# A change to a kernel

A Trainium2 kernel in raw Bass. Each change is traced through the code before it is run; then its result is given, and at the end why.

## The inputs

From the reference program:

~~~python
D_MODEL = 2048
BATCH = 1
SEQ = 256
DEPTH = 2
N_MIXERS = 4
EPS = 1e-6
SSM_D_INNER = 2 * D_MODEL
SSM_HEAD_DIM = 64
SSM_N_HEADS = SSM_D_INNER // SSM_HEAD_DIM
SSM_N_GROUPS = 8
SSM_HEADS_PER_GROUP = SSM_N_HEADS // SSM_N_GROUPS
SSM_D_STATE = 128
SSM_CONV = 4
SSM_CHUNK = 128
SSM_CONV_DIM = SSM_D_INNER + 2 * SSM_N_GROUPS * SSM_D_STATE
SSM_IN_DIM = SSM_D_INNER + SSM_CONV_DIM + SSM_N_HEADS
NSA_N_HEADS = 16
NSA_HEAD_DIM = D_MODEL // NSA_N_HEADS
NSA_KV_GROUPS = 4
NSA_HEADS_PER_GROUP = NSA_N_HEADS // NSA_KV_GROUPS
NSA_KV_DIM = NSA_KV_GROUPS * NSA_HEAD_DIM
NSA_CMP_STRIDE = 16
NSA_CMP_BLOCK = 2 * NSA_CMP_STRIDE
NSA_CMP_HIDDEN = 256
NSA_SEL_BLOCK = 64
NSA_TOP_N = 16
NSA_WINDOW = 512
NSA_Q_BLOCK = 32
NSA_IN_DIM = NSA_N_HEADS * NSA_HEAD_DIM + 6 * NSA_KV_DIM + 3 * NSA_N_HEADS
NSA_FORCE = 1e4
GDN_QK_HEADS = 16
GDN_V_HEADS = 32
GDN_HEAD_DIM = 128
GDN_KEY_DIM = GDN_QK_HEADS * GDN_HEAD_DIM
GDN_VAL_DIM = GDN_V_HEADS * GDN_HEAD_DIM
GDN_CONV = 4
~~~

The reference program's inputs, by name, type and shape:

~~~text
x: float32 [1, 256, 2048]
mix_norm: float32 [2, 2048]
ffn_norm: float32 [2, 2048]
ssm_w_in: float32 [1, 2048, 10304]
ssm_conv_w: float32 [1, 4, 6144]
ssm_conv_b: float32 [1, 6144]
ssm_dt_bias: float32 [1, 64]
ssm_a_log: float32 [1, 64]
ssm_d: float32 [1, 64]
ssm_norm: float32 [1, 4096]
ssm_w_out: float32 [1, 4096, 2048]
nsa_w_in: float32 [1, 2048, 5168]
nsa_q_norm: float32 [1, 128]
nsa_k_norm: float32 [1, 128]
nsa_cmp_pos: float32 [1, 32, 128]
nsa_cmp_k_w1: float32 [1, 4096, 256]
nsa_cmp_k_w2: float32 [1, 256, 128]
nsa_cmp_v_w1: float32 [1, 4096, 256]
nsa_cmp_v_w2: float32 [1, 256, 128]
nsa_w_out: float32 [1, 2048, 2048]
gdn_w_in: float32 [0, 2048, 12352]
gdn_conv_w: float32 [0, 4, 8192]
gdn_a_log: float32 [0, 32]
gdn_dt_bias: float32 [0, 32]
gdn_norm: float32 [0, 128]
gdn_w_out: float32 [0, 4096, 2048]
sgu_w_in: float32 [0, 2048, 8192]
sgu_norm: float32 [0, 4096]
sgu_w_s: float32 [0, 16, 128, 128]
sgu_b_s: float32 [0, 16, 128]
sgu_w_out: float32 [0, 4096, 2048]
ffn_w_gu: float32 [2, 2048, 11264]
ffn_conv_w: float32 [2, 3, 5632]
ffn_conv_b: float32 [2, 5632]
ffn_w_down: float32 [2, 5632, 2048]
~~~

## The kernel

This version passes the check below. Parts that the changes do not touch are left out, as marked.

~~~python
from contextlib import ExitStack
import numpy as np
import concourse.bass as bass
from concourse import mybir
P = 128
T = 256
L = 128
D_TILES = 2048 // P
RING = 4
UNIT = 8
EPS = 1e-6
GROUPS = 8
GH = 8
HD = 64
XT_G = 4
# ... lines 16 to 19 left out
HPG = 4
NCMP = T // 16 - 1
CMP_L = 32
CMP_N = 2 * KVG * NCMP
CMP_PAD = T - CMP_N
# ... lines 25 to 34 left out
for _name, _n in (("mix_norm", 2 * D_TILES), ("ffn_norm", 2 * D_TILES), ("ssm_conv_w", 6 * GROUPS * 4),
                  ("ssm_conv_b", 6 * GROUPS), ("ssm_d", S_TILES), ("ssm_norm", S_TILES),
                  ("ffn_conv_w", 2 * FFN_TILES * 3), ("ffn_conv_b", 2 * FFN_TILES), ("q_norm", 1),
                  ("k_norm", 1), ("pos", CMP_L)):
    CONST[_name] = _at
# ... lines 40 to 46 stand in the diff
        self.cuts = UNITS_OF[blocks]
        self.units = tiles * len(self.cuts)
        self.per_body = per_body
        self.body = per_body * len(self.cuts)
# ... lines 51 to 63 stand in the diff
    last = None
# ... lines 65 to 74 stand in the diff
    ctx = ExitStack()
    with ctx:
        def sb(name, shape, dt=F32, on=None):
            return (on or ctx).enter_context(nc.sbuf_tensor(name, shape, dt))
        def sem(name):
# ... lines 80 to 83 left out
        resid = sb("resid", [P, D_TILES, T])
        xn = sb("xn", [P, D_TILES, 2 * T], F32R)
# ... lines 86 to 89 left out
        cross = sb("cross", [P, 2, T])
# ... lines 91 to 121 left out
        with ExitStack() as st:
            with ExitStack() as st2:
                cin = [sb(f"cin{i}", [P, CMP_L * CMP_N + CMP_PAD], F32R, st2) for i in range(2)]
            o_nsa = sb("o_nsa", [P, D_TILES, 2 * T], F32R, st)
            kv = sb("kv", [P, 24, T], F32, st)
            q = sb("q", [P, D_TILES, T], F32, st)
# ... lines 128 to 151 left out
            kdiag = q[:, 0:8].rearrange("p a t -> p (a t)").rearrange("p (n k) -> p n k", k=L)
            keys = [kv[:, a:a + 2].rearrange("p a t -> p (a t)") for a in (8, 10, 16, 18)]
            krc = sb("krc", [P, KVG * NCMP], F32, st)
            q_st, qsq = q[:, 0:HPG], q[:, HPG:2 * HPG]
            prs = [pr2[:, 0], pr2[:, 1], q[:, 13:16].rearrange("p a t -> p (a t)").rearrange("p (b n) -> p b n", b=2)]
# ... lines 157 to 163 stand in the diff
        unit_rounded = sem("unit_rounded")
        unit_split = sem("unit_split")
        unit_used = sem("unit_used")
        cross_copied = sem("cross_copied")
        tile_out = sem("tile_out")
# ... lines 169 to 176 left out
        norm_y, xn_rounded, xn_ready = sem("norm_y"), sem("xn_rounded"), sem("xn_ready")
        raw_sum = sem("raw_sum")
# ... lines 179 to 206 left out
        def loop(eng, first, n, body):
            if n > first:
                body(first)
            if n - first == 2:
                body(first + 1)
            elif n - first > 2:
                with eng.Fori(first + 1, n) as i:
                    body(i)
        def bodies(eng, p, body):
            loop(eng, 0, p.n - 1, lambda i: body(i, (p.sizes * 3)[RING:]))
# ... lines 217 to 226 stand in the diff
            return cst[:, bass.ds(m + at, 1)]
        def is_body(i, n):
            return isinstance(i, int) and i == n
        def q_bodies(eng, body, attend):
            body(0)
# ... lines 232 to 238 left out
        def _(sp):
            def load(p):
                def body(i):
                    for v in range(p.body):
                        w = p.unit0 + v + i * p.body
# ... lines 244 to 250 stand in the diff
                loop(sp, 0, p.n, body)
            for c in range(4):
                sp.dma_start(resid[:, 4 * c:4 * c + 4], x_in[:, 4 * c:4 * c + 4]).then_inc(x_landed[c], 16)
            for name in order:
                load(ph[name])
            p = ph["down1"]
            def store(m):
                sp.wait_ge(tile_out, p.tile0 + 1 + m)
                sp.dma_start(out[:, m], resid[:, m]).then_inc(out_stored, 16)
            loop(sp, 0, D_TILES, store)
            sp.wait_ge(out_stored, 16 * D_TILES)
        @block.scalar
        def _(act):
            act.dma_start(cst[:], consts_in).then_inc(consts_landed, 16)
            act.dma_start(hc[:], head_in).then_inc(consts_landed, 16)
            def round_unit(c, n, i=0, step=0):
                if not n:
                    return
                w, slot = c + i * step, c % RING
                act.wait_ge(raw_landed[slot], (c // RING + 1) * 16 + i * (step * 16 // RING))
                if c >= RING:
                    act.wait_ge(unit_used, w - RING + 1)
# ... lines 273 to 283 stand in the diff
            def stream_norm(n, scratch):
                act.wait_ge(ssum_done, n + 1)
                act.activation(rstd[:], ps[2][:, 0:T], ACT.Sqrt, scale=1.0 / (D_TILES * P), bias=eps[:, 0:1]).then_inc(std_ready, 1)
                for k in range(4):
                    act.wait_ge(norm_y, 4 * n + k + 1)
                    act.activation(xn[:, 4 * k:4 * k + 4, 0:T], scratch[k % 2][:], ACT.Copy).then_inc(xn_rounded, 1)
# ... lines 290 to 294 left out
            def dt_body(i, nxt):
                p = ph["dt"]
                round_unit(p.unit0 + RING, nxt[0])
                round_unit(p.unit0 + RING + 1, nxt[1])
                take_cross(p, 0, 0)
                act.activation(hc[:, 1:2], hc[:, 1:2], ACT.Exp).then_inc(a_exp, 1)
                act.wait_ge(tile_out, 1)
# ... lines 302 to 305 left out
            def conv_first(p, g, k, c):
                n = 6 * g + c
                act.wait_ge(tile_out, p.tile0 + k + 1 + g * p.per_body)
                act.wait_ge(conv_act, n)
                act.activation(cv[:], xpad[:, 3:3 + T], ACT.Identity, scale=cst[:, bass.ds(n * 4 + (CONST["ssm_conv_w"] + 3), 1)],
                               bias=cst[:, bass.ds(n + CONST["ssm_conv_b"], 1)]).then_inc(conv_begun, 1)
            def conv_silu(g, c):
                dst = xf[:, c] if c < XT_G else bc[:, c - XT_G]
# ... lines 314 to 319 left out
                act.activation(dst, cv[:], ACT.Silu).then_inc(conv_act, 1)
            def z_silu(g, t):
                act.wait_ge(tile_out, ph["ssm"].tile0 + 7 + t + g * ph["ssm"].per_body)
                act.activation(sz[:, t], sz[:, t], ACT.Silu).then_inc(z_act, 1)
            def scan_sbt(g):
                act.wait_ge(turned, g + 1)
                act.activation(sbt[:], ps[4][:, 0:3 * L], ACT.Copy).then_inc(sbt_ready, 1)
# ... lines 327 to 330 left out
            def scan_decay(g, half):
                act.wait_ge(cum_masked, g + 1)
                for h in DECAY_HEADS[half]:
                    for c in range(2):
                        last = act.activation(wcum[:, h, c], wcum[:, h, c], ACT.Exp, bias=tk[:, 2 + c, bass.ds(g * GH + h, 1)])
                last.then_inc(decay_ready, 1)
            def scan_state(g):
                act.wait_ge(state_done, g + 1)
                act.activation(xw[:], ps[4][:], ACT.Copy).then_inc(state_ready, 1)
# ... lines 340 to 345 left out
            def scan_round(g):
                act.wait_ge(yn_ready, g + 1)
                act.activation(y_ssm[:, bass.ds(g * XT_G, XT_G), 0:T], yz[:], ACT.Copy).then_inc(y_rounded, 1)
            def ssm_body(g, nxt, scan=True):
                p = ph["ssm"]
                for v in range(p.body):
                    k = v // 2
                    round_unit(p.unit0 + RING + v, nxt[v], g, p.body)
# ... lines 354 to 357 left out
                    if v % 2:
                        take_cross(p, g, k)
                        if 1 <= k <= 6:
                            conv_silu(g, k - 1)
                    elif k >= 7:
# ... lines 363 to 367 left out
                    elif v == 10:
                        act.wait_ge(cum_ready, 2)
                        act.activation(wcum[0:HEADS, 6], wcum[0:HEADS, 5], ACT.Copy, scale=-1.0).then_inc(ncum_ready, 1)
                        act.activation(wcum[0:HEADS, 7, 0], wcum[0:HEADS, 5, 0], ACT.Exp, scale=-1.0,
                                       bias=wcum[0:HEADS, 5, 0, L - 1:L]).then_inc(wend_ready, 1)
                    elif v == 14:
                        act.wait_ge(tk_formed, 1)
                        act.activation(tk[:], ps[3][:, 0:5 * HEADS].rearrange("p (a h) -> p a h", a=5), ACT.Copy).then_inc(tk_ready, 1)
# ... lines 376 to 382 left out
            end = p.unit0 + p.units - p.body + RING
            ssm_body(p.n - 1, unit_sizes[end:end + p.body])
# ... lines 385 to 389 left out
            def weighted(n, m, p):
                act.wait_ge(tile_out, p.tile0 + 1 + m)
                act.activation(xn[:, bass.ds(m, 1), 0:T], resid[:, bass.ds(m, 1)], ACT.Copy, scale=norm_weight(n, m)).then_inc(xn_rounded, 1)
            def out_tiles(p, n):
                def body(i, nxt):
                    for v in range(p.body):
# ... lines 396 to 405 stand in the diff
                if n < 4:
                    weighted(n, D_TILES - 1, p)
# ... lines 408 to 420 stand in the diff
                                           scale=cst[:, bass.ds(j * 3 + (CONST["ffn_conv_w"] + 3 * l * FFN_TILES + 2), 1)],
                                           bias=cst[:, bass.ds(j + (CONST["ffn_conv_b"] + l * FFN_TILES), 1)]).then_inc(gconv_begun, 1)
                        if v == 3:
                            act.wait_ge(gtap, jj * 2 + 2)
                            act.wait_ge(h_formed, jj)
                            act.activation(gact[:], gcv[:], ACT.Silu).then_inc(gate_act, 1)
                        if v == 3:
                            take_cross(p_gu, j, 1)
                            act.wait_ge(h_formed, jj + 1)
                            act.activation(hid[:, bass.ds(j, 1), 0:T], up[:].rearrange("p (o t) -> p o t", o=1), ACT.Copy).then_inc(hid_rounded, 1)
                bodies(act, p_gu, body)
                out_tiles(p_down, 2 + 2 * l)
# ... lines 433 to 452 stand in the diff
                               cin_f[i].rearrange("p l g n -> p l (g n)"), ACT.Copy).then_inc(cin_rounded, 1)
            p = ph["kvs"]
            def kvs_body(i, nxt):
                for v in range(4):
                    round_unit(p.unit0 + RING + v, nxt[v], i, 4)
                    if v % 2:
                        take_cross(p, i, v // 2)
                    if is_body(i, 0) and v == 3:
                        cin_round(0)
                    if is_body(i, p.n - 1) and v == 0:
# ... lines 463 to 465 left out
            end = p.unit0 + RING
            for v in range(p.body):
                round_unit(end + v, unit_sizes[end + v])
                if v % 4 == 3:
                    k = v // 4
                    take_cross(p, 0, k, KVG * NCMP)
                    act.wait_ge(tile_out, p.tile0 + k + 1)
                    act.activation(chid[:, k], chid[:, k], ACT.Silu).then_inc(chid_ready, 1)
                if v <= 3:
                    n = v
                    act.wait_ge(cin_ready, 2)
                    act.wait_ge(tile_out, ph["kvs"].tile0 + 16)
                    act.activation(ksq[n], keys[n], ACT.Square).then_inc(ksq_ready, 1)
                if 5 <= v <= 8:
                    g = v - 5
                    act.wait_ge(vt_done, g + 1)
                    act.activation(kvt[:, g].rearrange("p a d -> p (a d)"), ps[2 + g][:], ACT.Copy).then_inc(vt_ready, 1)
# ... lines 483 to 494 left out
            def pt0_copy(G, h):
                act.wait_ge(turned_p, G * HPG + (h + 1))
                act.activation(pts[h % 2][:, 0, 0:3 * L], ps[6][:, 0:3 * L], ACT.Copy)
                act.activation(pts[h % 2][0:NCMP, 0, 3 * L:4 * L], ps[6][0:NCMP, 3 * L:4 * L], ACT.Copy).then_inc(pt0_ready, 1)
            def o_round(G, h):
                act.wait_ge(o_done, G * HPG + (h + 1))
                act.activation(o_nsa[:, bass.ds(G * HPG + h, 1), 0:T], ps[4 + h % 2][:, 0:T].rearrange("p (o t) -> p o t", o=1),
                               ACT.Copy).then_inc(o_rounded, 1)
# ... lines 503 to 516 left out
            def q_body(g):
                p = ph["q"]
                for v in range(p.body):
                    round_unit(p.unit0 + RING + v, UNIT, g, p.body)
                    if v % 2:
                        take_cross(p, g, v // 2)
                    if not is_body(g, 0):
                        attend(g - 1, v)
                    elif v == 1:
                        act.wait_ge(kcmp_done, 1)
                        act.activation(kcsq, ps[6][:, 0:KVG * NCMP], ACT.Square).then_inc(ksq_ready, 1)
                    elif v == 3:
                        act.wait_ge(kss_done, 2)
                        act.activation(krc[:], ps[6][:, P:P + KVG * NCMP], ACT.Sqrt, scale=1.0 / P,
                                       bias=eps[:, 0:1]).then_inc(kstd_ready, 1)
            q_bodies(act, q_body, attend)
            out_tiles(ph["nsa_out"], 3)
            ffn(1, ph["gu1"], ph["down1"])
# ... lines 535 to 546 stand in the diff
                for at in range(0, len(slots), 2):
                    pair = slots[at:at + 2]
                    for kb, cols in pair:
                        pe.matmul(acc[:, 0:2 * n], w_hi[:, slot, cols], x[:, kb, 0:2 * n], start=(kb == 0), stop=False)
                    for kb, cols in pair:
# ... lines 552 to 558 stand in the diff
                n = KVG * NCMP
                for b in range(UNIT):
                    kb = (v % 4) * UNIT + b
                    hi, lo = w_hi[:, slot, b * P:(b + 1) * P], w_lo[:, slot, b * P:(b + 1) * P]
                    xs = x[:, kb * CMP_N:kb * CMP_N + T]
                    wide = T if kb else T + n
                    if kb:
                        pe.matmul(acc[:, n:n + T], lo, xs, start=False, stop=False)
                    mm = pe.matmul(acc[:, 0:wide], hi, x[:, kb * CMP_N:kb * CMP_N + wide], start=(kb == 0), stop=(kb == p.blocks - 1))
                    if kb == 0:
                        mm = pe.matmul(acc[:, n:n + T], lo, xs, start=False, stop=False)
                mm.then_inc(unit_used, 1)
            def stream_norm(n):
# ... lines 572 to 582 stand in the diff
                    for v in range(p.body):
                        gemm_unit(p, i, v, x, n)
                loop(pe, first, p.n, body)
            pe.wait_ge(ones_set, 1)
            for c in range(4):
# ... lines 588 to 591 left out
            gemm_first(0, ph["dt"])
            pe.wait_ge(ident_set, 1)
            def turn_dt():
                pe.wait_ge(ncum_ready, 1)
                pe.wait_ge(wend_ready, 1)
                for a, src in enumerate((wcum[0:HEADS, 4, 0], wcum[0:HEADS, 4, 1], wcum[0:HEADS, 6, 0], wcum[0:HEADS, 6, 1],
# ... lines 598 to 600 left out
            def scan_turn(g):
# ... lines 602 to 606 left out
                for c in range(2):
                    cut = slice(c * L, (c + 1) * L)
                    for t in range(XT_G):
                        pe.transpose(ps[2 + c][:, t * P:(t + 1) * P], xf[:, t, cut], ident[:])
                    pe.matmul(ps[4][:, cut], bc[:, 0, cut], bc[:, 1, cut], start=True, stop=True)
# ... lines 612 to 632 left out
            def ssm_body(g, scan=True):
                for v in range(p.body):
                    gemm_unit(p, g, v, xn)
# ... lines 636 to 639 left out
                    elif v == 12:
# ... lines 641 to 650 left out
                for at, stage in ((0, scan_turn), (3, scan_state), (6, scan_y), (8, scan_sumsq)):
                    if at == v:
                        stage(GROUPS - 1)
            gemm(p, y_ssm, first=1)
            def ffn(l, p_gu, p_down):
# ... lines 656 to 669 stand in the diff
                    pe.wait_ge(cin_ready, v // 8 + 1)
                cmp_unit(ph["cmp"], v)
                if 2 <= v <= 5:
                    g = v - 2
                    pe.wait_ge(tile_out, ph["kvs"].tile0 + 16)
                    for a in range(4):
                        tile = (12, 20)[a // 2] + g
                        mm = pe.transpose(ps[2 + g][:, a * P:(a + 1) * P], kv[:, tile, (a % 2) * L:(a % 2 + 1) * L], ident[:])
# ... lines 678 to 705 left out
            kvf = kv[:].rearrange("p a t -> p (a t)")
# ... lines 707 to 714 left out
            def scores(G, h):
                pe.wait_ge(masked, G * HPG + h)
                pe.wait_ge(tile_out, ph["q"].tile0 + HPG + G * HPG)
                for b in range(2):
                    s = ps[2 + b]
                    key0 = (G + (8 + 8 * b)) * T
                    pe.matmul(s[:, 0:L], q_st[:, h, 0:L], kvf[:, bass.ds(key0, L)], start=True, stop=True)
                    pe.matmul(s[:, L:3 * L], q_st[:, h, L:T], kvf[:, bass.ds(key0, T)], start=True, stop=True)
                for c in range(2):
                    mm = pe.matmul(ps[2][:, 3 * L + c * NCMP:3 * L + (c + 1) * NCMP], q_st[:, h, c * L:(c + 1) * L],
                                   kcn[:, bass.ds(G * NCMP, NCMP)], start=True, stop=True)
# ... lines 726 to 736 left out
            def outputs(G, h):
# ... lines 738 to 741 left out
                if not isinstance(G, int) or G * HPG + h >= 2:
# ... lines 743 to 758 left out
            def q_body(g):
                if is_body(g, 1):
                    pe.wait_ge(k_ready, 5)
                for v in range(ph["q"].body):
                    gemm_unit(ph["q"], g, v, xn)
                    if not is_body(g, 0):
                        attend(g - 1, v)
                    elif v == 0:
                        compressed()
                    elif v == 2:
                        pe.wait_ge(ksq_ready, 5)
                        pe.matmul(ps[6][:, P:P + KVG * NCMP], ones[:], kcsq, start=True, stop=True).then_inc(kss_done, 1)
                    elif v == 3:
# ... lines 772 to 778 left out
            pe.wait_ge(o_ready, D_TILES)
            for v in range(2, ph["nsa_out"].body):
                gemm_unit(ph["nsa_out"], 0, v, o_nsa)
            gemm(ph["nsa_out"], o_nsa, first=1)
            ffn(1, ph["gu1"], ph["down1"])
        @block.vector
        def _(dve):
            TT, TS, STT = dve.tensor_tensor, dve.tensor_scalar, dve.scalar_tensor_tensor
            def split_unit(c, n, i=0, step=0):
                if not n:
                    return
                w, slot = c + i * step, c % RING
                dve.wait_ge(unit_rounded, w + 1)
# ... lines 792 to 798 stand in the diff
                    TT(dst, dst, rstd[:] if len(dst.shape) == 2 else rstd[:].unsqueeze(1), ALU.mult).then_inc(tile_out, 1)
                else:
                    summed.then_inc(tile_out, 1)
            def stream_rstd(n):
# ... lines 803 to 805 left out
            def stream_norm(n, scratch):
# ... lines 807 to 810 left out
                def rest(k):
                    dve.wait_ge(xn_rounded, 4 * n + k + 1)
                    TT(xn[:, 4 * k:4 * k + 4, T:2 * T], scratch[k % 2][:], xn[:, 4 * k:4 * k + 4, 0:T].bitcast(F32), ALU.subtract).then_inc(xn_ready, 1)
                for k in range(4):
                    if k == 2:
                        dve.wait_ge(xn_ready, 4 * n + 2)
                    for c in range(4):
                        m = 4 * k + c
                        last = STT(scratch[k % 2][:, c], resid[:, m], col(name, n // 2 * D_TILES + m), rstd[:], ALU.mult, ALU.mult)
# ... lines 820 to 826 left out
            for c in range(4):
                x = resid[:, 4 * c:4 * c + 4].rearrange("p a t -> p (a t)")
                dve.wait_ge(x_landed[c], 16)
                TT(xsq[c], x, x, ALU.mult).then_inc(xsq_ready, 1)
# ... lines 831 to 834 left out
            def dt_body(i, nxt):
                p = ph["dt"]
                split_unit(p.unit0 + RING, nxt[0])
                split_unit(p.unit0 + RING + 1, nxt[1])
                dve.wait_ge(cross_copied, 1)
                STT(h[0], ps[0][0:HEADS, 0:T], hc[:, 0:1], cross[0:HEADS, 0], ALU.add, ALU.add).then_inc(tile_out, 1)
                dve.wait_ge(tile_out, 1)
# ... lines 842 to 848 left out
            def dt_part(v):
                if v == 0:
                    dve.wait_ge(dt_exp, 1)
                    link(TS(h[2], h[1], 2.0, None, ALU.add))
                    link(dve.reciprocal(h[2], h[2]))
                if v == 1:
                    link(TT(h[2], h[2], h[1], ALU.mult))
                    link(TT(h[3], h[2], h[2], ALU.mult))
                    link(TS(h[1], h[3], 1.0 / 19, None, ALU.mult))
                if 2 <= v <= 5:
                    for k in (12 - 2 * v, 11 - 2 * v):
                        link(STT(h[1], h[1], 1.0 / (2 * k + 1), h[3], ALU.add, ALU.mult))
                if v == 6:
                    link(STT(h[1], h[1], 1.0, h[2], ALU.add, ALU.mult))
                    link(STT(h[4], h[1], 2.0, h[4], ALU.mult, ALU.add))
                if v == 7:
                    dve.wait_ge(a_exp, 1)
                    link(TS(h[6], h[4], hc[:, 1:2], -1.0, ALU.mult, ALU.mult))
                    for c in range(2):
                        dve.tensor_tensor_scan(wcum[0:HEADS, 5, c], ones[0:HEADS, 0:L], wcum[0:HEADS, 6, c], 0.0,
                                               ALU.mult, ALU.add).then_inc(cum_ready, 1)
            bodies(dve, ph["dt"], dt_body)
            def conv_pad(p, g, k):
                dve.wait_ge(conv_tap, 3 * (6 * g + k))
                tile_sum(p, g, k, xpad[:, 3:3 + T])
            def conv_tap_of(g, k, j):
# ... lines 875 to 879 left out
                STT(cv[:], xpad[:, j:j + T], cst[:, bass.ds(n * 4 + (CONST["ssm_conv_w"] + j), 1)], cv[:], ALU.mult, ALU.add).then_inc(conv_tap, 1)
            def per_head(a, g):
                return tk[:, a, bass.ds(g * GH, GH)].unsqueeze(2).broadcast_to([P, GH, HD])
            def scan_xdt(g):
# ... lines 884 to 886 left out
                for c in range(2):
                    last = TT(xdt[:, c].rearrange("p (h d) -> p h d", h=GH), ps[2 + c][:].rearrange("p (h d) -> p h d", h=GH), per_head(c, g), ALU.mult)
                last.then_inc(xdt_ready, 1)
                dve.wait_ge(xdt_ready, g + 1)
                TT(xw[:].rearrange("p (h d) -> p h d", h=GH), xdt[:, 0].rearrange("p (h d) -> p h d", h=GH), per_head(4, g), ALU.mult).then_inc(xw_ready, 1)
            def scan_w(g):
                dve.wait_ge(decay_ready, 3 * g + 3)
                dve.wait_ge(sbt_ready, g + 1)
                for c in range(2):
                    last = TT(wcum[:, :, c], wcum[:, :, c], sbt[:, c * L:(c + 1) * L].unsqueeze(1).broadcast_to([P, GH, L]), ALU.mult)
                last.then_inc(w_ready, 1)
            def scan_yz(g):
                dve.wait_ge(y_done, g + 1)
                dve.wait_ge(xd_ready, g + 1)
                for b in range(2):
                    pair = yz[:, 2 * b:2 * b + 2].rearrange("p a t -> p (a t)")
                    last = TT(pair, ps[2 + b][:], pair, ALU.add)
# ... lines 904 to 906 left out
                TT(yz[:], yz[:], sz[:], ALU.mult).then_inc(yz_step, 1)
            def scan_norm(g):
# ... lines 909 to 911 left out
                for t in range(XT_G):
                    last = STT(yz[:, t], yz[:, t], cst[:, bass.ds(g * XT_G + (CONST["ssm_norm"] + t), 1)], grs[:], ALU.mult, ALU.mult)
                last.then_inc(yn_ready, 1)
            def scan_rest(g):
                dve.wait_ge(y_rounded, g + 1)
                TT(y_ssm[:, bass.ds(g * XT_G, XT_G), T:2 * T], yz[:], y_ssm[:, bass.ds(g * XT_G, XT_G), 0:T].bitcast(F32), ALU.subtract).then_inc(y_ready, 1)
            SCAN_DVE = ((1, scan_xdt), (5, scan_w), (10, scan_yz), (15, scan_norm), (17, scan_rest))
            p = ph["ssm"]
            def ssm_body(g, nxt, scan=True):
                for v in range(p.body):
                    k = v // 2
                    taps = v % 2 == 0 and 1 <= k <= 6
                    split_unit(p.unit0 + RING + v, nxt[v], g, p.body)
# ... lines 925 to 937 left out
                    if v % 2 and k >= 6:
                        if k == 6 and scan:
                            dve.wait_ge(yz_step, 2 * g)
                        tile_sum(p, g, k, sz[:, k - 6])
# ... lines 942 to 944 left out
            end = p.unit0 + p.units - p.body + RING
            ssm_body(p.n - 1, unit_sizes[end:end + p.body])
# ... lines 947 to 950 left out
            def weighted_rest(n, m):
                flat = lambda a: a.rearrange("p o t -> p (o t)")
                dve.wait_ge(xn_rounded, XN_READY[n] - D_TILES + 1 + m)
                STT(flat(xn[:, bass.ds(m, 1), T:2 * T]), flat(resid[:, bass.ds(m, 1)]), norm_weight(n, m),
                    flat(xn[:, bass.ds(m, 1), 0:T]).bitcast(F32), ALU.mult, ALU.subtract).then_inc(xn_ready, 1)
            def out_tiles(p, n):
# ... lines 957 to 977 stand in the diff
            RESID = {ph[a].tile0: D_TILES * n for n, a in enumerate(("ssm_out", "down0", "nsa_out", "down1"))}
            def ffn(l, p_gu, p_down):
                dve.memset(gpad[:, 0:2], 0.0).then_inc(gpad_set, 1)
# ... lines 981 to 994 stand in the diff
                                    gcv[:], ALU.mult, ALU.add).then_inc(gtap, 1)
                                if a:
                                    dve.wait_ge(gtap, jj * 2 + 1)
                        if v == 3:
                            dve.wait_ge(hid_ready, jj)
                            tile_sum(p_gu, j, 1, up[:])
                            dve.wait_ge(tile_out, p_gu.tile0 + 2 + j * 2)
                            dve.wait_ge(gate_act, jj + 1)
                            TT(up[:], up[:], gact[:], ALU.mult).then_inc(h_formed, 1)
                            dve.wait_ge(hid_rounded, jj + 1)
                            row = hid[:, bass.ds(j, 1)].rearrange("p o t -> p (o t)")
                            TT(row[:, T:2 * T], up[:], row[:, 0:T].bitcast(F32), ALU.subtract).then_inc(hid_ready, 1)
                bodies(dve, p_gu, body)
                out_tiles(p_down, 2 + 2 * l)
# ... lines 1009 to 1030 stand in the diff
                dve.wait_ge(tile_out, ph["kvc"].tile0 + 8)
                for half in range(2):
                    a = CONST["pos"] + 16 * half
                    last = TT(cin_f[i][:, 16 * half:16 * half + 16, g],
                              kv[:, 4 * i + g].rearrange("p (n l) -> p l n", l=16)[:, :, half:half + NCMP],
                              cst[:, a:a + 16].unsqueeze(2).broadcast_to([P, 16, NCMP]), ALU.add)
                if g == KVG - 1:
                    last.then_inc(cin_formed, 1)
            def cin_rest(i):
                n = KVG * NCMP
                both = cin[i][:, 0:CMP_L * CMP_N].rearrange("p (l n) -> p l n", l=CMP_L)
                dve.wait_ge(cin_rounded, i + 1)
                TT(both[:, :, n:2 * n], cin_f[i].rearrange("p l g n -> p l (g n)"), both[:, :, 0:n].bitcast(F32), ALU.subtract).then_inc(cin_ready, 1)
            p = ph["kvs"]
            def kvs_body(i, nxt):
                for v in range(4):
                    split_unit(p.unit0 + RING + v, nxt[v], i, 4)
                    if v % 2:
                        tile_sum(p, i, v // 2, kv[:, bass.ds(i * 2 + (8 + v // 2), 1)].rearrange("p o t -> p (o t)"))
                    if is_body(i, 0):
                        cin_form(v // 2, 2 * (v % 2))
                        cin_form(v // 2, 2 * (v % 2) + 1)
                    if is_body(i, p.n - 1) and v in (1, 2):
# ... lines 1054 to 1060 left out
            for v in range(p.body):
                split_unit(p.unit0 + RING + v, unit_sizes[p.unit0 + RING + v])
                if v % 4 == 3:
                    tile_sum(p, 0, v // 4, chid[:, v // 4], KVG * NCMP)
# ... lines 1065 to 1069 left out
            def mask(G, h):
# ... lines 1071 to 1073 left out
                TT(prc[:, u, :, 0:NCMP], ps[2][:, 3 * L:3 * L + 2 * NCMP].rearrange("p (c n) -> p c n", c=2), mskc[:], ALU.add).then_inc(cmp_masked, 1)
                for b in range(2):
                    for c, cut in enumerate((slice(0, L), slice(L, 3 * L))):
                        last = dve.tensor_tensor_reduce(prs[u][:, b, cut], ps[2 + b][:, cut], msk[:, cut], 1.0, NEG,
                                                        ALU.add, ALU.max, mx[:, h, 2 * b + 2 + c:2 * b + 3 + c])
# ... lines 1079 to 1089 left out
            def normalise(G, h):
# ... lines 1091 to 1097 left out
                TT(cf[:, h].rearrange("p (b c) -> p b c", b=3), den[:, h].rearrange("p (b c) -> p b c", b=3),
                   gate_t[:].rearrange("p c (b h) -> p b c h", b=3)[:, :, :, bass.ds(H, 1)].rearrange("p b c o -> p b (c o)"),
# ... lines 1100 to 1102 left out
                TT(prc[:, u, :, 0:NCMP], prc[:, u, :, 0:NCMP], cf[:, h, 0:2].unsqueeze(2).broadcast_to([P, 2, NCMP]), ALU.mult)
                for c, cut in enumerate((slice(0, L), slice(L, 3 * L))):
                    rows = prs[u][:, :, cut]
                    last = TT(rows, rows, by_c[:, 1:3, c:c + 1].broadcast_to([P, 2, (c + 1) * L]), ALU.mult)
# ... lines 1107 to 1111 left out
            def o_rest(G, h):
                dve.wait_ge(o_rounded, G * HPG + (h + 1))
                row = o_nsa[:, bass.ds(G * HPG + h, 1)].rearrange("p o t -> p (o t)")
                TT(row[:, T:2 * T], ps[4 + h % 2][:, 0:T], row[:, 0:T].bitcast(F32), ALU.subtract).then_inc(o_ready, 1)
# ... lines 1116 to 1126 left out
            def q_body(g):
                p = ph["q"]
                for v in range(p.body):
                    split_unit(p.unit0 + RING + v, UNIT, g, p.body)
                    if v % 2:
                        if is_body(g, 0):
# ... lines 1133 to 1135 left out
                        tile_sum(p, g, v // 2, q_st[:, v // 2])
                    if not is_body(g, 0):
                        attend(g - 1, v)
                    elif v == 0:
                        norm_keys(3)
                    elif v == 2:
                        dve.wait_ge(vcmp_done, 1)
                        dve.tensor_copy(vcn[:].rearrange("p g d -> p (g d)"), ps[7][0:NCMP, :]).then_inc(vcmp_out, 1)
                    elif v == 4:
# ... lines 1145 to 1148 left out
                    elif v == 5:
                        dve.wait_ge(gt_done, 1)
                        dve.tensor_copy(gate_t[:].rearrange("p c h -> p (c h)"), ps[7][:, 0:96]).then_inc(gt_ready, 1)
                    elif v == 6:
# ... lines 1153 to 1158 left out
            ffn(1, ph["gu1"], ph["down1"])
        @block.gpsimd
        def _(pool):
# ... lines 1162 to 1166 left out
            def stream_squares(n, p):
                def ready(m):
                    pool.wait_ge(tile_out, p.tile0 + 1 + m)
                def add(m):
                    ready(m)
                    row = resid[:, bass.ds(m, 1)].rearrange("p o t -> p (o t)")
                    pool.wait_ge(ssq_step, D_TILES * (n - 1) + m)
                    pool.tensor_tensor(psq[:], row, row, ALU.mult).then_inc(sq_formed, 1)
                    pool.wait_ge(sq_formed, (D_TILES - 1) * (n - 1) + m)
                    pool.tensor_tensor(ssq[:], ssq[:], psq[:], ALU.add).then_inc(ssq_step, 1)
                ready(0)
                pool.tensor_tensor(ssq[:], resid[:, 0], resid[:, 0], ALU.mult).then_inc(ssq_step, 1)
                loop(pool, 1, D_TILES, add)
# ... lines 1180 to 1183 left out
            def sum_squares(g):
                pool.wait_ge(ysq_ready, g + 1)
                pool.tensor_tensor(xdt[:, 0], xdt[:, 0], xdt[:, 1], ALU.add).then_inc(sq_half, 1)
                pool.wait_ge(sq_half, g + 1)
                pool.tensor_tensor(xdt[:, 0, 0:T], xdt[:, 0, 0:T], xdt[:, 0, T:2 * T], ALU.add).then_inc(sq_summed, 1)
            def scan(g):
                pool.wait_ge(y_done, g)
                pool.dma_start(wcum[:].rearrange("p h c l -> p h (c l)"), cum_dram[bass.ds(g * GH, GH), :].partition_broadcast(P)).then_inc(cum_landed, 16)
                pool.dma_start(cex[:], cum_dram[bass.ds(g * GH, GH), L:T].partition_broadcast(P)).then_inc(cum_landed, 16)
                if not is_body(g, 0):
# ... lines 1194 to 1197 left out
                pool.tensor_tensor(yz[:], xf[:], cst[:, bass.ds(g * XT_G + CONST["ssm_d"], XT_G)].unsqueeze(2).broadcast_to([P, XT_G, T]),
# ... lines 1199 to 1209 left out
            stream_squares(2, ph["down0"])
# ... lines 1211 to 1222 left out
            def stage(G):
                pool.wait_ge(o_done, G * HPG)
                pool.tensor_copy(v_st, kvt[:, bass.ds(G, 1)].rearrange("p o a d -> p (o a d)"))
                pool.tensor_copy(vcs[:], vcn[:, bass.ds(G, 1)].rearrange("p o d -> p (o d)")).then_inc(staged, 1)
            def query_squares(g):
                for h in range(HPG):
                    pool.wait_ge(tile_out, ph["q"].tile0 + (h + 1) + g * HPG)
# ... lines 1230 to 1241 left out
def blocks_of(w, order=None):
    k, m = w.shape[0] // P, w.shape[1] // P
    b = w.reshape(k, P, m, P).transpose(2, 1, 0, 3).reshape(m, P, k * P)
    return np.ascontiguousarray(b if order is None else b[order])
# ... lines 1246 to 1249 left out
def kernel(**inputs):
    import concourse.bacc as bacc
    from concourse.bass_utils import run_bass_kernel_spmd
    a = {k: np.asarray(v) for k, v in inputs.items()}
# ... lines 1254 to 1265 left out
    nq = D_TILES * P
# ... lines 1267 to 1276 left out
    arrays = {
        "x_in": a["x"][0].reshape(T, D_TILES, P).transpose(2, 1, 0),
# ... lines 1279 to 1282 left out
        "w_gu0": blocks_of(a["ffn_w_gu"][0], gate_up),
        "w_gu1": blocks_of(a["ffn_w_gu"][1], gate_up),
        "w_down0": blocks_of(a["ffn_w_down"][0]),
        "w_down1": blocks_of(a["ffn_w_down"][1]),
        "w_nsa_in": nsa_in,
# ... lines 1288 to 1291 left out
    arrays = {k: np.ascontiguousarray(v) for k, v in arrays.items()}
    assert arrays["consts_in"].shape == (P, N_CONST)
    nc = bacc.Bacc("TRN2", target_bir_lowering=False, num_devices=1)
    args = {k: nc.dram_tensor(k, v.shape, mybir.dt.from_np(v.dtype), kind="ExternalInput").ap() for k, v in arrays.items()}
    out = nc.dram_tensor("out", (P, D_TILES, T), F32, kind="ExternalOutput").ap()
# ... lines 1297 to 1300 left out
~~~

## The check

Each version is built for the chip and then run in the instruction-level simulator with its race detector on. The run must end, and the outputs must be finite and agree with the reference within bounds. A version can fail by a data race, a semaphore race, a deadlock, NaN or inf, wrong values, a read of memory that it has not written, or a refusal by the build. The simulator fills memory that was never written with NaN and refuses most reads of bytes that still belong to an earlier tile. The race detector takes semaphore waits and drains, with what follows from them, as order. Queue order serves between TensorE's matmuls and transposes, except in the row-tile case below; on another engine it does not order a compute instruction's write after an earlier compute instruction's read, whatever the distance. It also counts as data races, when nothing orders them, two engines on one PSUM bank and 32-partition quadrant, reads included; two matmuls from different row tiles of one tiling mode into one bank and quadrant; and two Pool instructions in which different Q7 cores both read or both write the same 16 partitions, the cores being counted from each operand's start partition. A wait on an engine's compute instruction covers its earlier compute instructions. Most reads of SBUF or PSUM bytes last written under another tensor's name are refused, padding included.

## Change 1, to the kernel above

~~~diff
--- before.py
+++ after.py
@@ -40,7 +40,7 @@
     _at += _n
 N_CONST = _at
 class Phase:
-    def __init__(self, before, blocks, tiles, dram, first_tile=0, per_body=2, banks=None, together=1):
+    def __init__(self, before, blocks, tiles, dram, first_tile=0, per_body=2, banks=None, together=1, first_banks=None):
         self.unit0 = before.unit0 + before.units if before else 0
         self.tile0 = before.tile0 + before.tiles if before else 0
         self.blocks, self.tiles, self.dram, self.first = blocks, tiles, dram, first_tile
@@ -51,13 +51,16 @@
         self.n = tiles // per_body
         self.banks = banks or [(self.tile0 + k) % 2 for k in range(per_body)]
         self.bank_age = len(banks) if banks else 2
+        self.first_banks = first_banks
         cuts = range(len(self.cuts))
         self.order = [(k, c) for k in range(per_body) for c in cuts]
-        if together > 1:
-            self.order.sort(key=lambda u: (u[0] // together, u[1] == cuts[-1]))
-        self.ends = {v: k for v, (k, c) in enumerate(self.order) if c == cuts[-1]}
+        self.first_order = sorted(self.order, key=lambda u: (u[0] // together, u[1] == cuts[-1]) if together > 1 else u)
         assert self.n == 1 or (self.body % RING == 0 and per_body % 2 == 0)
         self.sizes = [self.cuts[c] for k, c in self.order]
+    def plan(self, i):
+        return self.first_order if isinstance(i, int) and i == 0 else self.order
+    def ends(self, i):
+        return {v: k for v, (k, c) in enumerate(self.plan(i)) if c == len(self.cuts) - 1}
 def trunk(nc, x_in, consts_in, head_in, w_ssm_in, w_ssm_out, w_gu0, w_gu1, w_down0, w_down1, w_nsa_in,
           w_cmp, w_cmp2, w_nsa_out, out):
     ph = {}
@@ -65,10 +68,10 @@
     for name, blocks, tiles, dram, first, per, *more in (
             ("dt", 16, 1, w_ssm_in, 0, 1), ("ssm", 16, 80, w_ssm_in, 1, 10, [1, 5, 6, 7, 0]),
             ("ssm_out", 32, 16, w_ssm_out, 0, 4, [1, 5, 6, 7], 4),
-            ("gu0", 16, 88, w_gu0, 0, 2), ("down0", 44, 16, w_down0, 0, 2),
-            ("gates", 16, 1, w_nsa_in, 0, 1), ("kvc", 16, 8, w_nsa_in, 1, 2), ("kvs", 16, 16, w_nsa_in, 9, 2),
+            ("gu0", 16, 88, w_gu0, 0, 2, None, 2, [3, 4]), ("down0", 44, 16, w_down0, 0, 2),
+            ("kvc", 16, 8, w_nsa_in, 1, 2, None, 2, [3, 4]), ("gates", 16, 1, w_nsa_in, 0, 1), ("kvs", 16, 16, w_nsa_in, 9, 2),
             ("cmp", 32, 4, w_cmp, 0, 4), ("q", 16, 16, w_nsa_in, 25, HPG), ("nsa_out", 16, 16, w_nsa_out, 0, 4, [0, 1, 2, 3], 2),
-            ("gu1", 16, 88, w_gu1, 0, 2), ("down1", 44, 16, w_down1, 0, 2)):
+            ("gu1", 16, 88, w_gu1, 0, 2, None, 2, [5, 6]), ("down1", 44, 16, w_down1, 0, 2)):
         last = ph[name] = Phase(last, blocks, tiles, dram, first, per, *more)
     order = list(ph)
     unit_sizes = [n for name in order for n in ph[name].sizes * ph[name].n]
@@ -157,7 +160,9 @@
             pts = [pt[:], q[:, 9:13].rearrange("p (b a) t -> p b (a t)", b=2)]
             v_st = kv[:, 6:8].rearrange("p a t -> p (a t)")
         ps = [ctx.enter_context(nc.psum_tensor(f"ps{i}", [P, 2 * T], F32)) for i in range(8)]
-        def bank(p, k):
+        def bank(p, i, k):
+            if p.first_banks and isinstance(i, int) and i == 0:
+                return ps[p.first_banks[k]]
             return ps[p.banks[k % len(p.banks)]]
         cum_dram = nc.dram_tensor("cum_scratch", (HEADS, T), F32, kind="Internal").ap()
         raw_landed = [sem(f"raw_landed{i}") for i in range(RING)]
@@ -217,10 +222,9 @@
             end = p.unit0 + p.units - p.body + RING
             body(p.n - 1, [unit_sizes[w] if w < len(unit_sizes) else 0 for w in range(end, end + p.body)])
         SCALED, n_scaled = {}, 0
-        for name in ("gu0", "gates", "kvc", "kvs", "q", "gu1"):
+        for name in ("gu0", "kvc", "gates", "kvs", "q", "gu1"):
             SCALED[ph[name].tile0] = n_scaled
             n_scaled += ph[name].tiles
-        NORM_OF = {ph["gu0"].tile0: 1, ph["gates"].tile0: 2, ph["gu1"].tile0: 3}
         XN_READY = [4, 4 + D_TILES, 4 + 2 * D_TILES, 4 + 3 * D_TILES]
         def norm_weight(n, m):
             at = CONST["ffn_norm" if n % 2 else "mix_norm"] + n // 2 * D_TILES
@@ -244,7 +248,7 @@
                         slot = (p.unit0 + v) % RING
                         if not isinstance(w, int) or w >= RING:
                             sp.wait_ge(unit_split, w - RING + 1)
-                        k, c = p.order[v]
+                        k, c = p.plan(i)[v]
                         m = i * p.per_body + (k + p.first)
                         c0, n = sum(p.cuts[:c]), p.sizes[v]
                         sp.dma_start(raw[:, slot, 0:n * P], p.dram[m, :, c0 * P:(c0 + n) * P]).then_inc(raw_landed[slot], 16)
@@ -273,11 +277,11 @@
                 act.activation(w_hi[:, slot, 0:n * P], raw[:, slot, 0:n * P], ACT.Copy).then_inc(unit_rounded, 1)
             def take_cross(p, i, k, n=T):
                 t = p.tile0 + k + i * p.per_body
-                end = next(v for v in p.ends if p.ends[v] == k)
+                end = next(v for v, ended in p.ends(i).items() if ended == k)
                 act.wait_ge(unit_used, p.unit0 + end + 1 + i * p.body)
-                if p.bank_age > 2:
+                if p.bank_age > 2 or p.first_banks and (is_body(i, 0) or is_body(i, 1)):
                     act.wait_ge(tile_out, t - 1)
-                act.activation(cross[:, (p.tile0 + k) % 2, 0:n], bank(p, k)[:, n:2 * n], ACT.Copy).then_inc(cross_copied, 1)
+                act.activation(cross[:, (p.tile0 + k) % 2, 0:n], bank(p, i, k)[:, n:2 * n], ACT.Copy).then_inc(cross_copied, 1)
             def stream_std(n):
                 act.wait_ge(ssum_done, n + 1)
                 act.activation(rstd[:], ps[2][:, 0:T], ACT.Sqrt, scale=1.0 / (D_TILES * P), bias=eps[:, 0:1]).then_inc(std_ready, 1)
@@ -396,10 +400,10 @@
                         round_unit(p.unit0 + RING + v, nxt[v], i, p.body)
                         if n < 4 and v == 0 and not is_body(i, 0):
                             weighted(n, i * p.per_body - 1, p)
-                        if v in p.ends:
-                            if n < 4 and p.ends[v]:
-                                weighted(n, i * p.per_body + (p.ends[v] - 1), p)
-                            take_cross(p, i, p.ends[v])
+                        if n < 4 and v - 1 in p.ends(i):
+                            weighted(n, i * p.per_body + p.ends(i)[v - 1], p)
+                        if v in p.ends(i):
+                            take_cross(p, i, p.ends(i)[v])
                         if p is ph["ssm_out"] and is_body(i, 0):
                             last_scan_step(v)
                 bodies(act, p, body)
@@ -408,13 +412,14 @@
             def ffn(l, p_gu, p_down):
                 def body(j, nxt):
                     jj = j + l * FFN_TILES
+                    gate_at = 2 if is_body(j, 0) else 1
                     for v in range(4):
                         round_unit(p_gu.unit0 + RING + v, nxt[v], j, 4)
-                        if v == 1 and is_body(j, 0):
+                        if v == gate_at and is_body(j, 0):
                             stream_std(1 + 2 * l)
-                        if v == 1:
+                        if v == gate_at:
                             take_cross(p_gu, j, 0)
-                        if v == 2:
+                        if v == gate_at + 1:
                             act.wait_ge(tile_out, p_gu.tile0 + 1 + 2 * j)
                             act.wait_ge(gate_act, jj)
                             act.activation(gcv[:], gpad[:, 2:2 + T], ACT.Identity,
@@ -433,20 +438,19 @@
             out_tiles(ph["ssm_out"], 1)
             ffn(0, ph["gu0"], ph["down0"])
             def plain_tiles(p, body_extra=None):
-                per = len(p.cuts)
                 def body(i, nxt):
                     for v in range(p.body):
                         round_unit(p.unit0 + RING + v, nxt[v], i, p.body)
-                        if v == 1 and p is ph["gates"]:
+                        if v == 2 and p is ph["kvc"] and is_body(i, 0):
                             stream_std(2)
-                        if v % per == per - 1:
-                            take_cross(p, i, v // per)
+                        if v in p.ends(i):
+                            take_cross(p, i, p.ends(i)[v])
                 bodies(act, p, body)
             act.dma_start(w2[:], w_cmp2).then_inc(w2_landed, 16)
+            plain_tiles(ph["kvc"])
             plain_tiles(ph["gates"])
             act.wait_ge(tile_out, ph["gates"].tile0 + 1)
             act.activation(gate[:], gate[:], ACT.Exp, scale=-1.0).then_inc(gexp_ready, 1)
-            plain_tiles(ph["kvc"])
             def cin_round(i):
                 act.wait_ge(cin_formed, i + 1)
                 act.activation(cin[i][:, 0:CMP_L * CMP_N].rearrange("p (l n) -> p l n", l=CMP_L)[:, :, 0:KVG * NCMP],
@@ -535,12 +539,14 @@
         @block.tensor
         def _(pe):
             def gemm_unit(p, i, v, x, n=T):
-                k, cut = p.order[v]
+                k, cut = p.plan(i)[v]
                 k0, slot = sum(p.cuts[:cut]), (p.unit0 + v) % RING
                 t = p.tile0 + k
-                acc = bank(p, k)
+                acc = bank(p, i, k)
                 before = p.bank_age
-                if cut == 0 and (not isinstance(i, int) or t + i * p.per_body >= before):
+                if p.first_banks and is_body(i, 1):
+                    pe.wait_ge(tile_out, p.tile0)
+                elif cut == 0 and not (p.first_banks and is_body(i, 0)) and (not isinstance(i, int) or t + i * p.per_body >= before):
                     pe.wait_ge(tile_out, t - before + 1 + i * p.per_body)
                 slots = [(k0 + b, slice(b * P, (b + 1) * P)) for b in range(p.sizes[v])]
                 pe.wait_ge(unit_split, p.unit0 + v + 1 + i * p.body)
@@ -552,7 +558,7 @@
                         mm = pe.matmul(acc[:, n:2 * n], w_lo[:, slot, cols], x[:, kb, 0:n], start=False, stop=(kb == p.blocks - 1))
                 mm.then_inc(unit_used, 1)
             def cmp_unit(p, v):
-                k, x, slot, acc = v // 4, cin[v // 8], (p.unit0 + v) % RING, bank(p, v // 4)
+                k, x, slot, acc = v // 4, cin[v // 8], (p.unit0 + v) % RING, bank(p, 0, v // 4)
                 if v % 4 == 0:
                     pe.wait_ge(tile_out, p.tile0 + k - 1)
                 pe.wait_ge(unit_split, p.unit0 + v + 1)
@@ -572,11 +578,14 @@
                 pe.wait_ge(ssq_step, D_TILES * n)
                 pe.matmul(ps[2][:, 0:T], ones[:], ssq[:], start=True, stop=True).then_inc(ssum_done, 1)
             def gemm_first(n, p):
+                second = [c for k, c in p.plan(0)].index(1)
                 for v in range(p.body):
-                    if v < 2:
-                        pe.wait_ge(xn_ready, 2 * v + 2 if n == 0 else XN_READY[n] - D_TILES // 2 * (1 - v))
+                    if v == 0:
+                        pe.wait_ge(xn_ready, 2 if n == 0 else XN_READY[n] - D_TILES // 2)
+                    if v == second:
+                        pe.wait_ge(xn_ready, XN_READY[n])
                     gemm_unit(p, 0, v, xn)
-                    if v == 1 and n:
+                    if v == second and n:
                         stream_norm(n)
             def gemm(p, x, first=0, n=T):
                 def body(i):
@@ -656,14 +665,15 @@
                 gemm_first(1 + 2 * l, p_gu)
                 gemm(p_gu, xn, first=1)
                 for v in range(p_down.body):
-                    k, c = p_down.order[v]
+                    k, c = p_down.plan(0)[v]
                     if k == 0:
                         pe.wait_ge(hid_ready, l * FFN_TILES + sum(p_down.cuts[:c + 1]))
                     gemm_unit(p_down, 0, v, hid)
                 gemm(p_down, hid, first=1)
             ffn(0, ph["gu0"], ph["down0"])
-            gemm_first(2, ph["gates"])
-            gemm(ph["kvc"], xn)
+            gemm_first(2, ph["kvc"])
+            gemm(ph["kvc"], xn, first=1)
+            gemm(ph["gates"], xn)
             gemm(ph["kvs"], xn)
             for v in range(ph["cmp"].body):
                 if v % 8 == 0:
@@ -792,7 +802,7 @@
                 TT(w_lo[:, slot, 0:n * P], raw[:, slot, 0:n * P], w_hi[:, slot, 0:n * P].bitcast(F32), ALU.subtract).then_inc(unit_split, 1)
             def tile_sum(p, i, k, dst, n=T):
                 dve.wait_ge(cross_copied, p.tile0 + k + 1 + i * p.per_body)
-                summed = TT(dst, bank(p, k)[:, 0:n], cross[:, (p.tile0 + k) % 2, 0:n], ALU.add)
+                summed = TT(dst, bank(p, i, k)[:, 0:n], cross[:, (p.tile0 + k) % 2, 0:n], ALU.add)
                 if p.tile0 in SCALED:
                     summed.then_inc(raw_sum, 1)
                     dve.wait_ge(raw_sum, SCALED[p.tile0] + k + 1 + i * p.per_body)
@@ -957,21 +967,21 @@
                 def body(i, nxt):
                     for v in range(p.body):
                         split_unit(p.unit0 + RING + v, nxt[v], i, p.body)
-                        if n < 4 and v == 1 and not is_body(i, 0):
+                        if n < 4 and v == 0 and not is_body(i, 0):
                             weighted_rest(n, i * p.per_body - 1)
+                        if n < 4 and v - 1 in p.ends(i):
+                            weighted_rest(n, i * p.per_body + p.ends(i)[v - 1])
                         if p is ph["ssm_out"] and is_body(i, 0):
                             last_scan_step(v)
-                        if v in p.ends:
-                            k = p.ends[v]
+                        if v in p.ends(i):
+                            k = p.ends(i)[v]
                             t = (p.tile0 + k) % 2
-                            if n < 4 and k:
-                                weighted_rest(n, i * p.per_body + (k - 1))
                             m = i * p.per_body + k
                             row = resid[:, bass.ds(m, 1)].rearrange("p o t -> p (o t)")
                             dve.wait_ge(cross_copied, p.tile0 + k + 1 + i * p.per_body)
                             TT(row, row, cross[:, t], ALU.add).then_inc(resid_step, 1)
                             dve.wait_ge(resid_step, RESID[p.tile0] + k + 1 + i * p.per_body)
-                            TT(row, bank(p, k)[:, 0:T], row, ALU.add).then_inc(tile_out, 1)
+                            TT(row, bank(p, i, k)[:, 0:T], row, ALU.add).then_inc(tile_out, 1)
                 bodies(dve, p, body)
                 if n < 4:
                     weighted_rest(n, D_TILES - 1)
@@ -981,14 +991,15 @@
                 dve.wait_ge(gpad_set, l + 1)
                 def body(j, nxt):
                     jj = j + l * FFN_TILES
+                    gate_at = 2 if is_body(j, 0) else 1
                     for v in range(4):
                         split_unit(p_gu.unit0 + RING + v, nxt[v], j, 4)
-                        if v == 1 and is_body(j, 0):
+                        if v == gate_at and is_body(j, 0):
                             stream_rstd(1 + 2 * l)
-                        if v == 1:
+                        if v == gate_at:
                             dve.wait_ge(gtap, jj * 2)
                             tile_sum(p_gu, j, 0, gpad[:, 2:2 + T])
-                        if v == 2:
+                        if v == gate_at + 1:
                             dve.wait_ge(gconv_begun, jj + 1)
                             for a in (1, 0):
                                 STT(gcv[:], gpad[:, a:a + T], cst[:, bass.ds(j * 3 + (CONST["ffn_conv_w"] + 3 * l * FFN_TILES + a), 1)],
@@ -1009,22 +1020,21 @@
             out_tiles(ph["ssm_out"], 1)
             ffn(0, ph["gu0"], ph["down0"])
             def plain_tiles(p, dst):
-                per = len(p.cuts)
                 def body(i, nxt):
                     for v in range(p.body):
                         split_unit(p.unit0 + RING + v, nxt[v], i, p.body)
-                        if v == 1 and p is ph["gates"]:
+                        if v == 2 and p is ph["kvc"] and is_body(i, 0):
                             stream_rstd(2)
-                        if v % per == per - 1:
-                            tile_sum(p, i, v // per, dst(i * p.per_body + v // per))
+                        if v in p.ends(i):
+                            tile_sum(p, i, p.ends(i)[v], dst(i * p.per_body + p.ends(i)[v]))
                 bodies(dve, p, body)
+            plain_tiles(ph["kvc"], lambda m: kv[:, bass.ds(m, 1)].rearrange("p o t -> p (o t)"))
             plain_tiles(ph["gates"], lambda m: gate[:])
             TT(kqn[:], col("k_norm"), col("q_norm"), ALU.mult).then_inc(kqn_ready, 1)
             dve.wait_ge(gexp_ready, 1)
             TS(gate[:], gate[:], 1.0, None, ALU.add).then_inc(gsig_step, 1)
             dve.wait_ge(gsig_step, 1)
             dve.reciprocal(gate[:], gate[:]).then_inc(gsig_step, 1)
-            plain_tiles(ph["kvc"], lambda m: kv[:, bass.ds(m, 1)].rearrange("p o t -> p (o t)"))
             for i in range(2):
                 dve.memset(cin[i][:, CMP_L * CMP_N:].bitcast(F32), 0.0)
             def cin_form(i, g):
~~~

### Trace

1. The hunks, in order.
- `Phase`: adds `first_banks`. `together` now sorts only `first_order`, which `plan(0)` returns; other trips take `order`. `ends` becomes a method.
- Table: gu0 and kvc get together 2 with banks [3, 4], gu1 gets [5, 6]. kvc moves ahead of gates.
- `bank(p, i, k)`: takes the trip.
- `SCALED` is reordered; `NORM_OF` is removed.
- sp loads follow `plan(i)`.
- `take_cross`: new condition on its `tile_out` wait, guarding `cross`.
- `out_tiles` (scalar and vector): `weighted` and `weighted_rest` move to the step after a tile's end.
- `ffn`: `gate_at` is 2 on trip 0.
- `plain_tiles`: follows `ends`; kvc carries the norm and runs before gates.
- `gemm_unit`: new `tile_out` waits. `gemm_first`: waits by `second`.
- Calls on tensor and vector are reordered.

2. Numbering. tile0: dt 0, ssm 1, ssm_out 81, gu0 97, down0 185, kvc 201, gates 209, kvs 210. kvc banks are [1, 0], gates [1], kvs [0, 1], so normal banks still alternate across the boundaries. `SCALED` follows the new tile order, so the `raw_sum` count agrees. DRAM tiles keep `first_tile` 1 and 0, so the weights match.

3. Trip 0 of gu0 and kvc. With two cuts, the plan is (0,0), (1,0), (0,1), (1,1) and `ends(0)` is {2: 0, 3: 1}. `second` is `[0,0,1,1].index(1)` = 2. Could the norm deadlock? PE runs u0 and u1 after half of xn, waits for all of xn, runs u2, then forms the sum in `ps[2]`. The scalar engine reaches `stream_std` at v == 2 after rounding u6, which needs `unit_used` through u2. PE supplies that before `stream_norm` and the sum right after it. No cycle. Weight loads and matmuls use the same plan.

4. First banks. Are 3 and 4 free at gu0? The start waits on `xn_ready` from ssm_out tiles, after the scan whose results they use. At kvc they were last used by gu0 trip 0, long finished by h_formed and down0. gu1 on 5 and 6 follows `o_ready` and nsa_out. Exact scan tails are partly left out; no printed line shows a conflict.

5. `out_tiles`. ssm_out trip 0, if it has four cuts of 8, ends at v = 12..15; at v = 13 the scalar engine runs `weighted(0)` on `tile_out`, which the vector engine raised at v = 12 once its cross copy came. At v = 13 the vector `weighted_rest` waits for that rounding. The tile ending at the last v is taken at the next trip's v == 0 or after the loop. In down0 the ends are again followed by the v - 1 test. Each tile is weighted once; no circular wait.

6. Trip 1 on PE. `gemm(..., first=1)` gives `loop(pe, 1, n, body)`, so `body(1)` has an int and `is_body(i, 1)` holds. PE waits only `tile_out >= p.tile0`. Banks 1 and 0 were last read by earlier phases, so that is enough for PSUM, trip 0 being in 3 and 4. It does not say that tile0 itself has been summed. On trip 2, the ordinary wait is t - 1 = tile0 + 3, which covers tile0 + 2 in the same bank. PSUM closes.

7. `cross` has two halves, by tile parity. Tile t overwrites the half read for t - 2. Previously PE's wait on `tile_out >= t - 1` before tile t, carried by `unit_used`, ordered the overwrite. After step 6 that no longer holds on trip 1, so `take_cross` needs its own wait. Its condition is `p.first_banks and (is_body(i, 0) or is_body(i, 1))`. Is i an int on trip 1 of the scalar engine?

8. `bodies` calls `loop(eng, 0, p.n - 1, ...)`. kvc has n = 4, so the bound is 3: `body(0)`, then `n - first` = 3 > 2 gives `eng.Fori(1, 3)`, then body(3). Trip 1 is inside the hardware loop with a register i. `is_body` requires `isinstance(i, int)`, so it is False and no `tile_out` wait is emitted. gu0 and gu1 have n = 44 and `Fori(1, 43)`, with the same result.

9. Does anything else order it in gu0 and gu1? At trip 0, v == 3, the scalar engine waits `tile_out, p_gu.tile0 + 1 + 2 * j`, so tile0 has been summed. Later it waits `h_formed, jj + 1`, which the vector engine raises after waiting `tile_out >= tile0 + 2`. Both halves are free before trip 1. The FFN closes by these waits.

10. kvc, U = its unit0. Vector trip 0: split U+4 at v = 0; U+5 at v = 1; U+6, then `stream_rstd(2)` and `tile_sum` of tile 201 at v = 2; U+7 and tile 202 at v = 3. `tile_sum` reads `cross[:, 1]` for 201.
Scalar trip 0 copies 201 at v = 2 after waiting `tile_out >= 200`, and 202 at v = 3 after waiting `tile_out >= 201`. The latter covers tiles through 200, not 201.

11. Scalar trip 1, v = 0: round U+8 needs `unit_used >= U+5` and the raw load, which sp issued after `unit_split >= U+5`. v = 1: round U+9 needs `unit_used >= U+6` and a load after `unit_split >= U+6`. Then `take_cross` for k = 0 has end 1 and waits `unit_used >= U+2+4` = U+6, before writing `cross[:, 203 % 2]` = `cross[:, 1]`.
PE's U+5 waited `tile_out >= 201` and `unit_split >= U+6`. That split is the vector engine's v = 1 instruction, before the read of tile 201. Does the norm chain help? `stream_std(2)` waits `ssum_done`, and the vector then consumes its result; nothing in the printed scalar code waits on the vector's later sum. Thus no printed wait between the scalar write for 203 and the vector read for 201 orders them.

12. Remaining places. Tile 204 overwrites `cross[:, 0]`, read for 202 at v = 3. PE's U+7 needs `unit_split >= U+8`, vector v = 3's split, again before the sum of 202, so this half is open too. From trip 2, PE waits `tile_out >= 204` before 205, which orders the halves again. gates waits `tile_out >= 208`. New operands keep their shapes and engines; PSUM reads stay on the scalar and vector engines.

13. Ranking. The unordered write after read on `cross` in kvc trip 1 exists on every schedule for a detector that goes by waits, whatever the timing. Wrong values would need the scalar engine really to overtake the vector sum. No earlier deadlock or refusal was found. The forecast is a data race on `cross` between the scalar copy of tile 203 and the vector sum of tile 201.

Verdict before the run: it fails with a data race (chance of passing: 6 in 100).

### Result

The version failed with a data race.

~~~text
RaceCondition: Single-core race (core 0)
WRITE(cross) without proper synchronization with prior op READ(cross) which is DVE instruction #1341, but this WRITE is only synchronized with DVE instructions through #1338.
Prior Instruction I-11685 : DVE TensorTensor wait:S[cross_copied]>=202 out=[dt.float32@kv_set:[[6144, 128], [1, 256]]] in=[dt.float32@ps3_set:[[512, 128], [1, 256]], dt.float32@cross_set+256:[[512, 128], [1, 256]]] op=AluOpType.add  update:S[raw_sum]++1
Current Instruction I-2979 : ACT Activation wait:S[unit_used]>=R[Activation_tmp_2974] out=[dt.float32@cross_set+256:[[512, 128], [1, 256]]] in=[dt.float32@ps1_set+256:[[512, 128], [1, 256]], 0, 1, 0] func=ActivationFunctionType.Copy  update:S[cross_copied]++1
~~~

## Trying a fix

Steps 8, 10 and 11 found it: DVE #1341 reads `cross_set+256` for tile 201 (`cross_copied` >= 202), while the ACT write for tile 203 covers DVE only through #1338. The `tile_out` wait must also be emitted inside `Fori`; testing `first_banks` alone supplies it.

~~~diff
--- before.py
+++ after.py
@@ -280,5 +280,5 @@
                 end = next(v for v, ended in p.ends(i).items() if ended == k)
                 act.wait_ge(unit_used, p.unit0 + end + 1 + i * p.body)
-                if p.bank_age > 2 or p.first_banks and (is_body(i, 0) or is_body(i, 1)):
+                if p.bank_age > 2 or p.first_banks:
                     act.wait_ge(tile_out, t - 1)
                 act.activation(cross[:, (p.tile0 + k) % 2, 0:n], bank(p, i, k)[:, n:2 * n], ACT.Copy).then_inc(cross_copied, 1)
~~~

The copy of tile 203 now waits for `tile_out` >= 202, hence for the sum of 201; tile 204 waits for 203 and the sum of 202. Register trips in `ssm` already use this wait form. Each awaited sum needs only earlier work, so no cycle appears. The risk is a fault later in `gates`, `nsa_out` or `gu1`, hidden by this early stop; the printed waits there seem to close. Chance of passing: 86 in 100.

The patched version passed the check.

The run confirms that the wait inside `Fori` removes the race and that nothing hidden behind it fails the check; the patched version was not run on a chip. The patch cures the fault. From trip 2 on the wait repeats an order that PE's own `tile_out` wait already gives. PE's trip 1 wait could be raised to t - 1 instead, at the cost of the early start that the change gave trip 1.

## Why change 1 failed

The rule comes from the check: only semaphore waits and drains, with what follows from them, order two engines. Before the change, PE's wait for `tile_out` >= t - 1, carried by `unit_used`, protected each half of `cross`. The Trainium skill's overview calls unsynchronised engine access to one memory a real hazard, so on a chip the vector engine could read a half of `cross` that is already overwritten; whether it would in practice was not run.

The trace in hindsight. Steps 8, 10 and 11 decided it and hold. Step 12's second open half, tile 204 over the read for tile 202, recounts correctly; the patched version waits for `tile_out` >= 203 there. The pass also settles, for the simulator, step 4's doubt about the first banks, which rested on left-out lines, and it shows no harm in the order that step 5 traced on an assumption of four cuts.

To carry over. When a change drops or lowers a producer-side wait on one loop trip and adds a consumer-side wait selected by an integer index test, check whether each engine's loop splitting gives that trip a Python integer or a register, and which shared buffers the old wait also protected.
